# A change to a kernel

A Trainium2 kernel in Tile for eight cores. Each change is traced through the code before it is run; then its result is given, and at the end why.

## The inputs

From the reference program:

~~~python
D_MODEL = 1024
BATCH = 1
SEQ = 256
DEPTH = 2
N_HEADS = 8
HEAD_DIM = 64
QK_WIDTH = 2 * N_HEADS * HEAD_DIM
V_WIDTH = N_HEADS * 2 * HEAD_DIM
Q_BLOCK = 128
ATTN_SCALE = HEAD_DIM ** -0.5
CONV_WIDTH = 31
D_FF = 3584
N_EXPERTS = 8
TOP_K = 2
PLE_DIM = 256
N_EVEN = (DEPTH + 1) // 2
N_ODD = DEPTH // 2
NORM_EPS = 1e-6
LN_EPS = 1e-5
kernel_name = 'hybrid_diffattn_conformer_moe_ple'
~~~

The reference program's inputs, by name, type and shape, before any split over the cores:

~~~text
x: bfloat16 [1, 256, 1024]
p: bfloat16 [2, 1, 256, 256]
mix_norm_g: bfloat16 [2, 1024]
ffn_norm_g: bfloat16 [2, 1024]
attn_w_qkv: bfloat16 [1, 1024, 3072]
attn_w_o: bfloat16 [1, 1024, 1024]
attn_g_q: bfloat16 [1, 2, 64]
attn_g_k: bfloat16 [1, 2, 64]
attn_lam_q1: bfloat16 [1, 64]
attn_lam_k1: bfloat16 [1, 64]
attn_lam_q2: bfloat16 [1, 64]
attn_lam_k2: bfloat16 [1, 64]
attn_g_sub: bfloat16 [1, 128]
conv_w_pw1: bfloat16 [1, 1024, 2048]
conv_b_pw1: bfloat16 [1, 2048]
conv_w_dw: bfloat16 [1, 31, 1024]
conv_b_dw: bfloat16 [1, 1024]
conv_ln_g: bfloat16 [1, 1024]
conv_ln_b: bfloat16 [1, 1024]
conv_w_pw2: bfloat16 [1, 1024, 1024]
conv_b_pw2: bfloat16 [1, 1024]
ffn_w_gate: bfloat16 [1, 1024, 3584]
ffn_w_up: bfloat16 [1, 1024, 3584]
ffn_w_down: bfloat16 [1, 3584, 1024]
moe_w_router: bfloat16 [1, 1024, 8]
moe_b_router: bfloat16 [1, 8]
moe_w_gate: bfloat16 [1, 8, 1024, 3584]
moe_w_up: bfloat16 [1, 8, 1024, 3584]
moe_w_down: bfloat16 [1, 8, 3584, 1024]
ple_w_proj: bfloat16 [2, 256, 1024]
ple_norm_g: bfloat16 [2, 1024]
ple_gate_norm_g: bfloat16 [2, 1024]
ple_w_gate: bfloat16 [2, 1024, 1024]
~~~

## The kernel

This version passes the check below. Parts that the changes do not touch are left out, as marked.

~~~python
from concourse import mybir
import concourse.bass as bass
from concourse import dve_ops
C8 = ("core_a", "core_b", "hbm")
BF = mybir.dt.bfloat16
HF = mybir.dt.float16
I32 = mybir.dt.int32
U32 = mybir.dt.uint32
F32 = mybir.dt.float32
AF = mybir.ActivationFunctionType
OP = mybir.AluOpType
AX = mybir.AxisListType
GROUPS = [list(range(8))]
def input_shard_spec():
    return {
        "p": (None, None, C8, None),
        "conv_w_dw": (None, None, C8),
        "conv_b_dw": (None, C8),
# ... lines 19 to 26 left out
def kernel(tc, ins, outs):
    nc = tc.nc
    V, A, P, T, S = nc.vector, nc.scalar, nc.gpsimd, nc.tensor, nc.sync
    def dep(inst, on):
        tc.add_manual_dep(
            inst.ins, on.ins.name,
            mybir.DependencyInfo(mybir.DependencyClass.Sync, mybir.DependencyReason.DATA),
            reason="load after send",
# ... lines 35 to 41 stand in the diff
        YB = [ybp.tile([128, 512], F32, name=f"yb{i}") for i in range(4)]
        pid = S.partition_id()
# ... lines 44 to 65 stand in the diff
        S.dma_start(out=wo[:], in_=ins["attn_w_o"][0])
        x0 = sb.tile([128, 256], BF, name="x0")
        for j in range(4):
            S.dma_start(out=x0[32 * j:32 * j + 32, :], in_=ins["x"][0][bass.ds(pid * 32, 32), j * 256:(j + 1) * 256])
        g4_ = wk.tile([128, 2064], BF, name="g4", tag="ydst")
# ... lines 71 to 90 stand in the diff
            if gate_dep[0] is not None:
                dep(i, gate_dep[0])
        NB = 4
        W = []
        for i in range(NB):
            wg_ = sb.tile([128, 8 * 448 + 64], BF, name=f"wg{i}")
            wu_ = sb.tile([128, 8 * 448 + 64], BF, name=f"wu{i}")
            wd_ = sb.tile([128, 4, 1024], BF, name=f"wd{i}")
            P.memset(wg_[:, 3584:3648], 0.0)
            P.memset(wu_[:, 3584:3648], 0.0)
            P.memset(wd_[64:128, 3, :], 0.0)
            W.append((wg_, wu_, wd_))
        def load_ff(w, g, u, d, parts="gud"):
            wg, wu, wd = w
            if "g" in parts:
                load(wg[:, 0:3584].rearrange("p (k f) -> p k f", k=8), g.rearrange("(k p) f -> p k f", p=128))
            if "u" in parts:
                load(wu[:, 0:3584].rearrange("p (k f) -> p k f", k=8), u.rearrange("(k p) f -> p k f", p=128))
# ... lines 109 to 126 stand in the diff
                        pattern=[[-1, 128]], channel_multiplier=1)
        idh = sb.tile([128, 128], HF, name="idh")
        V.tensor_copy(out=idh[:], in_=ident[:])
        idf = sb.tile([128, 128], F32, name="idf")
        V.tensor_copy(out=idf[:], in_=ident[:])
        mask = sb.tile([128, 256], BF, name="mask")
        V.memset(mask[:], 0.0)
        P.affine_select(out=mask[:, 128:256], in_=mask[:, 128:256], compare_op=OP.is_ge, fill=-1e30, base=0,
                        pattern=[[-1, 128]], channel_multiplier=1)
        onesf = sb.tile([1, 128], F32, name="onesf")
        V.memset(onesf[:], 1.0)
        onesb = sb.tile([1, 128], BF, name="onesb")
# ... lines 139 to 144 stand in the diff
            t = sb.tile([n, 128], BF, name=nm)
            P.memset(t[:], 1.0)
            P.affine_select(out=t[:], in_=t[:], compare_op=OP.is_ge, fill=0.0, base=0, pattern=[[1, 128]],
                            channel_multiplier=-w)
            P.affine_select(out=t[:], in_=t[:], compare_op=OP.is_ge, fill=0.0, base=w - 1, pattern=[[-1, 128]],
                            channel_multiplier=w)
            return t
        iota = sb.tile([128, 513], HF, name="iota")
        P.iota(iota[:], pattern=[[1, 513]], base=0, channel_multiplier=0, allow_small_or_imprecise_dtypes=True)
        tri = sb.tile([128, 128], BF, name="tri")
        P.memset(tri[:], 1.0)
        P.affine_select(out=tri[:], in_=tri[:], compare_op=OP.is_gt, fill=0.0, base=0, pattern=[[1, 128]],
                        channel_multiplier=-1)
        ones = sb.tile([128, 128], BF, name="ones")
        P.memset(ones[:], 1.0)
# ... lines 160 to 162 left out
        V.tensor_reduce(out=e32[:], in_=idf[:].rearrange("p (j t) -> p t j", j=4), axis=AX.X, op=OP.add)
        m4 = sb.tile([128, 4, 32], F32, name="m4")
        V.tensor_scalar(out=m4[:], in0=e32[:].unsqueeze(1).to_broadcast([128, 4, 32]), scalar1=1.0 / 1024, scalar2=None, op0=OP.mult)
        e16 = sb.tile([128, 16], F32, name="e16")
        V.tensor_reduce(out=e16[:], in_=idf[:].rearrange("p (r t) -> p t r", r=8), axis=AX.X, op=OP.add)
        m8 = sb.tile([128, 8, 16], F32, name="m8")
        V.tensor_scalar(out=m8[:], in0=e16[:].unsqueeze(1).to_broadcast([128, 8, 16]), scalar1=1.0 / 1024, scalar2=None, op0=OP.mult)
        def sel(val, nm):
            t = sb.tile([128, 2, 32], BF, name=nm)
            V.memset(t[:], 0.0)
            for h in range(2):
                V.tensor_scalar(out=t[:, h, h * 16:(h + 1) * 16], in0=e16[:], scalar1=val, scalar2=None, op0=OP.mult)
            return t
        sel1 = sel(1.0, "sel1")
        selA = sel(16.0, "selA")
        def rsqrt(out, in_):
# ... lines 179 to 198 stand in the diff
            A.activation(out=junk[:], in_=x_all[:, b, :], func=AF.Square, accum_out=ss[:, b:b + 1])
        rs = wk.tile([128, 2], F32, name="rs")
# ... lines 201 to 218 stand in the diff
        A.activation(out=le[:], in_=ls[:], func=AF.Exp)
# ... lines 220 to 270 stand in the diff
            V.scalar_tensor_tensor(out=at[:, 0:n], in0=pe[:, 1, 0:n], scalar=rl[:, 1:2], in1=pe[:, 0, 0:n],
                                   op0=OP.mult, op1=OP.add)
            ap_ = ps([128, 2, 128], HF)
# ... lines 274 to 279 stand in the diff
        T.matmul(oTp[:, 128:256], lhsT=vv[:, 1, :], rhs=aT[:, 1, 128:256], start=False, stop=True)
        oT = sb.tile([128, 256], HF, name="oT")
        V.tensor_scalar(out=oT[:].rearrange("p (h s t) -> p s h t", h=2, s=8),
                        in0=oTp[:].rearrange("p (s h t) -> p s h t", s=8, h=2), scalar1=gs8[:, 0:1], scalar2=None, op0=OP.mult)
        osq = sb.tile([128, 256], BF, name="osq")
        A.activation(out=osq[:].rearrange("p (h s t) -> p s h t", h=2, s=8),
                     in_=oTp[:].rearrange("p (s h t) -> p s h t", s=8, h=2), func=AF.Square)
# ... lines 287 to 296 stand in the diff
                                                     rearrange="R (S t) h d -> S (R t) h d")
                gate_dep[0] = cc.last_trigger
                cc.wait_inc(cc.sems[0], inc, acquire=[dst[:]])
        def allgather(dst, src):
            with tc.collective(replica_groups=GROUPS, shared_outs=[dst[:]], sems=1) as cc:
                inc = cc.remote_dma_broadcast_einops(dst[:], src[:], remote_sem=cc.sems[0],
                                                     repeat="R (h t) d -> S (R t) h d", sizes={"h": 2})
                gate_dep[0] = cc.last_trigger
                cc.wait_inc(cc.sems[0], inc, acquire=[dst[:]])
        def reduce_q(ydst, s):
            xp = ps([128, 256])
            for j in range(4):
                for h in range(2):
                    T.matmul(xp[32 * j:32 * j + 32, :], lhsT=s[:, h, :], rhs=ydst[:, h, j * 256:(j + 1) * 256],
                             start=(h == 0), stop=(h == 1), tile_position=(0, 32 * j))
            return xp
        ysrc = wk.tile([128, 2, 1024], HF, name="ysrc", tag="ysrc")
        for h in range(2):
            for n in range(2):
                yp = ps([128, 512])
                T.matmul(yp[:], lhsT=oT[:, h * 128:(h + 1) * 128], rhs=wo[:, n * 512:(n + 1) * 512], start=True, stop=True)
                if n == 0:
# ... lines 319 to 334 stand in the diff
            T.matmul(gp_[:], lhsT=sel4[:], rhs=g4[:, 2 * i:2 * i + 2, :], start=True, stop=True)
            A.copy(out=gq[:, 2 * i:2 * i + 2, :], in_=gp_[:])
        lnp_ = ps([128, 2, 128])
# ... lines 338 to 343 stand in the diff
        def token_rstd(x):
            j_ = wk.tile([128, 256], BF, name="sqj")
            s1 = wk.tile([128, 1], F32, name="s1")
            A.activation(out=j_[:], in_=x[:], func=AF.Square, accum_out=s1[:])
            mp = ps([128, 1])
            T.matmul(mp[:], lhsT=m4[:].rearrange("p j t -> p (j t)"), rhs=s1[:], start=True, stop=True)
            r1 = wk.tile([128, 1], F32, name="r1")
            V.tensor_scalar(out=r1[:], in0=mp[:], scalar1=1e-6, scalar2=None, op0=OP.add)
            r2 = wk.tile([128, 1], F32, name="r2")
            rsqrt(r2[:], r1[:])
            return r2
        def ple_e(i):
            pp = ps([128, 2, 32], BF)
            for k in range(2):
                T.transpose(pp[:, k, :], p_own[:, i, k * 128:(k + 1) * 128], ident[0:32, 0:32])
            pT = wk.tile([128, 2, 32], BF, name="pT")
            V.tensor_copy(out=pT[:], in_=pp[:])
            ep = ps([128, 256])
            for j in range(4):
                for k in range(2):
                    T.matmul(ep[32 * j:32 * j + 32, :], lhsT=pT[:, k, :], rhs=wproj[:, i, k, j * 256:(j + 1) * 256],
                             start=(k == 0), stop=(k == 1), tile_position=(0, 32 * j))
            e_ = wk.tile([128, 256], F32, name="e_", tag="fa")
            V.tensor_scalar(out=e_[:], in0=ep[:], scalar1=1.0, scalar2=None, op0=OP.mult)
            r = token_rstd(e_)
            eh = sb.tile([128, 256], F32, name=f"eh{i}")
            V.scalar_tensor_tensor(out=eh[:], in0=e_[:], scalar=r[:, 0:1], in1=gq[:, PLE0 + i, :], op0=OP.mult, op1=OP.mult)
            V.tensor_scalar(out=eh[:], in0=eh[:], scalar1=0.5, scalar2=None, op0=OP.mult)
            return eh
        def normq(x, g, dt, r=None):
            r = r or token_rstd(x)
            h = wk.tile([128, 256], dt, name="hq" + str(dt)[-4:])
            V.scalar_tensor_tensor(out=h[:], in0=x[:], scalar=r[:, 0:1], in1=gq[:, g, :], op0=OP.mult, op1=OP.mult)
            return h
        def to_rows(h, dst, idn):
            for n in range(2):
                tp = ps([32, 512])
                for jj in range(2):
                    j = 2 * n + jj
                    T.matmul(tp[:, jj * 256:(jj + 1) * 256], lhsT=idn[:, 32 * j:32 * j + 32], rhs=h[:], start=True, stop=True)
                if n == 0:
                    V.tensor_copy(out=dst[:, 0:512], in_=tp[:])
                else:
                    A.copy(out=dst[:, 512:1024], in_=tp[:])
        def gather_T(src, dt, idn):
            hT = wk2.tile([128, 8, 256], dt, name="hT", tag="xs")
            for k2 in range(4):
                pt = ps([128, 2, 256], dt)
                for kk in range(2):
                    k = k2 * 2 + kk
                    for h in range(2):
                        T.transpose(pt[:, kk, h * 128:(h + 1) * 128], src[:, h, k * 128:(k + 1) * 128], idn[:])
                if k2 % 2 == 0:
                    V.tensor_copy(out=hT[:, k2 * 2:k2 * 2 + 2, :], in_=pt[:])
                else:
                    A.copy(out=hT[:, k2 * 2:k2 * 2 + 2, :], in_=pt[:])
            return hT
        h1s = wk.tile([32, 1024], HF, name="h1s", tag="hs")
        to_rows(normq(x1, FFN0, HF), h1s, idh)
# ... lines 403 to 409 stand in the diff
            wg, wu, wd = w
            act = wk2.tile([128, 4, 256], HF, name="act")
            for c, (f0, fn) in enumerate(FC):
                gp = ps([128, 256])
                up = ps([128, 256])
                for k in range(8):
                    T.matmul(gp[0:fn, :], lhsT=wg[:, k * 448 + f0:k * 448 + f0 + fn], rhs=hT[:, k, :], start=(k == 0), stop=(k == 7))
                for k in range(8):
                    T.matmul(up[0:fn, :], lhsT=wu[:, k * 448 + f0:k * 448 + f0 + fn], rhs=hT[:, k, :], start=(k == 0), stop=(k == 7))
                sl = wk2.tile([128, 256], F32, name="sl")
                A.activation(out=sl[0:fn, :], in_=gp[0:fn, :], func=AF.Silu)
                V.scalar_tensor_tensor(out=act[0:fn, c, :], in0=sl[0:fn, :], scalar=1.0 / 16, in1=up[0:fn, :],
                                       op0=OP.mult, op1=OP.mult)
            yp = YB
# ... lines 424 to 427 left out
                                 rhs=wd[0:fn, c, n * 512:(n + 1) * 512], start=(c == 0), stop=(c == 3))
            return yp
        def reduce_scatter(yp, dt, s):
            ysrc = wk.tile([128, 2, 1024], dt, name="ysrc", tag="ysrc")
            ydst = wk.tile([128, 2, 1024], dt, name="ydst", tag="ydst")
            for h in range(2):
                V.tensor_copy(out=ysrc[:, h, 0:512], in_=yp[h * 2][:])
# ... lines 435 to 442 stand in the diff
        xp = reduce_scatter(yp, HF, selA)
        load_e(1, "gu")
        x2 = wk.tile([128, 256], F32, name="x2", tag="xb")
        V.tensor_tensor(out=x2[:], in0=xp[:], in1=x1[:], op=OP.add)
        def q_matmul(xT, w):
            zp = ps([128, 256])
            for k in range(8):
# ... lines 450 to 453 left out
        def q_T(h, dt, idn):
            tp = ps([128, 2, 128], dt)
            for b in range(2):
                T.transpose(tp[:, b, :], h[:, b * 128:(b + 1) * 128], idn[:])
            xT = wk.tile([128, 4, 2, 32], dt, name="xT" + str(dt)[-4:])
            V.tensor_copy(out=xT[:].rearrange("p j b t -> p b j t"), in_=tp[:].rearrange("p b (j t) -> p b j t", j=4))
            return xT[:].rearrange("p j b t -> p (j b) t")
        def ple(i, x, w, eh, name, tag):
            zp = q_matmul(q_T(normq(x, GATE0 + i, HF), HF, idh), w)
            z = wk.tile([128, 256], F32, name="z", tag="fa")
            A.activation(out=z[:], in_=zp[:], func=AF.Tanh, scale=0.5)
            y = wk.tile([128, 256], F32, name=name, tag=tag)
            V.scalar_tensor_tensor(out=y[:], in0=z[:], scalar=1.0, in1=eh[:], op0=OP.add, op1=OP.mult)
            V.tensor_tensor(out=y[:], in0=y[:], in1=x[:], op=OP.add)
            return y
        x3 = ple(0, x2, gate0, eh0, "x3", "xa")
        h3s = wk.tile([32, 1024], HF, name="h3s", tag="hs")
        to_rows(normq(x3, MIX1, HF), h3s, idh)
        h3a = wk.tile([128, 2, 1024], HF, name="h3a", tag="ydst")
        allgather(h3a, h3s)
        load_e(1, "d")
        load_e(2, "gu")
        h3T = gather_T(h3a, HF, idh)
        dps = ps([128, 32], BF)
# ... lines 478 to 485 stand in the diff
        V.tensor_scalar(out=bgh[:], in0=vt[:, 11:12], scalar1=0.5, scalar2=None, op0=OP.mult)
        unat = sb.tile([128, 30 + 256], HF, name="unat")
        V.memset(unat[:, 0:30], 0.0)
        ap1 = ps([128, 256])
        gp1 = ps([128, 256])
        for j, pp in ((1, gp1), (0, ap1)):
            for k in range(8):
                T.matmul(pp[:], lhsT=pw1[:, k, j * 128:(j + 1) * 128], rhs=h3T[:, k, :], start=(k == 0), stop=(k == 7))
        tg = wk.tile([128, 256], F32, name="tg", tag="fa")
        A.activation(out=tg[:], in_=gp1[:], func=AF.Tanh, scale=0.5, bias=bgh[:, 0:1])
        a1 = wk.tile([128, 256], F32, name="a1", tag="fb")
        V.tensor_scalar(out=a1[:], in0=ap1[:], scalar1=vt[:, 10:11], scalar2=None, op0=OP.add)
        for h in range(2):
            V.scalar_tensor_tensor(
                out=unat[:, 30:286].rearrange("p (s h t) -> p s h t", s=8, h=2)[:, :, h, :],
                in0=tg[:, h * 128:(h + 1) * 128].rearrange("p (s t) -> p s t", s=8), scalar=1.0,
                in1=a1[:, h * 128:(h + 1) * 128].rearrange("p (s t) -> p s t", s=8), op0=OP.add, op1=OP.mult)
        cp = ps([128, 256])
        for k in range(31):
            T.matmul(cp[:], lhsT=diag[:, k, :], rhs=unat[:, k:k + 256], start=(k == 0), stop=(k == 30))
        cT = sb.tile([128, 2, 128], HF, name="cT")
        V.tensor_scalar(out=cT[:].rearrange("p h (s t) -> p s h t", s=8),
                        in0=cp[:].rearrange("p (s h t) -> p s h t", s=8, h=2),
                        scalar1=vt[:, 9:10], scalar2=None, op0=OP.add)
        c_src = sb.tile([128, 2, 128], HF, name="c_src")
        c_dst = sb.tile([128, 2, 128], HF, name="c_dst")
        csp = ps([128, 2, 128], HF)
        for h in range(2):
            T.transpose(csp[:, h, :], cT[:, h, :], idh[:])
# ... lines 515 to 521 stand in the diff
        for h in range(2):
            A.activation(out=cj[:], in_=c_dst[:, h, :], func=AF.Square, accum_out=st[:, 1, h:h + 1])
        lnp = ps([128, 2, 2])
        T.matmul(lnp[:], lhsT=m8[:].rearrange("p r t -> p (r t)"), rhs=st[:], start=True, stop=True)
        ln = sb.tile([128, 4, 2], F32, name="ln")
        V.tensor_copy(out=ln[:, 0, :], in_=lnp[:, 0, :])
        V.scalar_tensor_tensor(out=ln[:, 1, :], in0=ln[:, 0, :], scalar=-1.0, in1=ln[:, 0, :], op0=OP.mult, op1=OP.mult)
        V.scalar_tensor_tensor(out=ln[:, 1, :], in0=lnp[:, 1, :], scalar=1e-5, in1=ln[:, 1, :], op0=OP.add, op1=OP.add)
        rsqrt(ln[:, 2, :], ln[:, 1, :])
        un = wk.tile([128, 2, 128], F32, name="un", tag="fa")
        for h in range(2):
            V.tensor_scalar(out=un[:, h, :], in0=c_dst[:, h, :], scalar1=ln[:, 0, h:h + 1], scalar2=ln[:, 2, h:h + 1],
                            op0=OP.subtract, op1=OP.mult)
        V.tensor_tensor(out=un[:], in0=un[:], in1=lnq[:, 0:1, :].to_broadcast([128, 2, 128]), op=OP.mult)
        V.tensor_tensor(out=un[:], in0=un[:], in1=lnq[:, 1:2, :].to_broadcast([128, 2, 128]), op=OP.add)
        sw = wk.tile([128, 2, 128], HF, name="sw")
        A.activation(out=sw[:], in_=un[:], func=AF.Silu)
        swp = ps([128, 2, 128], HF)
        for h in range(2):
            T.transpose(swp[:, h, :], sw[:, h, :], idh[:])
        swT = wk.tile([128, 8, 2, 16], HF, name="swT")
        V.tensor_copy(out=swT[:].rearrange("p r h t -> p h r t"), in_=swp[:].rearrange("p h (r t) -> p h r t", r=8))
        x3b = wk.tile([128, 256], F32, name="x3b", tag="fb")
        V.tensor_tensor(out=x3b[:], in0=x3[:], in1=gq[:, BPW2, :], op=OP.add)
        x4p = q_matmul(swT[:].rearrange("p r h t -> p r (h t)"), pw2)
        x4 = wk.tile([128, 256], F32, name="x4", tag="xb")
        V.tensor_tensor(out=x4[:], in0=x4p[:], in1=x3b[:], op=OP.add)
        wrf = sb.tile([128, 8, 8], F32, name="wrf")
        A.copy(out=wrf[:], in_=wr[:])
        brp = ps([32, 8])
        T.matmul(brp[:], lhsT=onesb[:, 0:32], rhs=br[:], start=True, stop=True)
        brb = sb.tile([32, 8], F32, name="brb")
        V.tensor_copy(out=brb[:], in_=brp[:])
        h4f = normq(x4, FFN1, F32)
        h4b = wk.tile([128, 256], BF, name="h4b")
        A.copy(out=h4b[:], in_=h4f[:])
# ... lines 558 to 562 left out
        to_rows(h4b, h4s, ident)
        lg = sb.tile([32, 8], F32, name="lg")
        V.tensor_tensor(out=lg[:], in0=rp[:], in1=brb[:], op=OP.add)
        mx = sb.tile([32, 8], F32, name="mx")
        V.max(out=mx[:], in_=lg[:])
        w12 = sb.tile([32, 3], F32, name="w12")
        V.tensor_tensor(out=w12[:, 2:3], in0=mx[:, 0:1], in1=mx[:, 1:2], op=OP.subtract)
        A.activation(out=w12[:, 2:3], in_=w12[:, 2:3], func=AF.Tanh, scale=0.5)
        V.tensor_scalar(out=w12[:, 0:1], in0=w12[:, 2:3], scalar1=0.5, scalar2=0.5, op0=OP.mult, op1=OP.add)
        V.tensor_scalar(out=w12[:, 1:2], in0=w12[:, 2:3], scalar1=-0.5, scalar2=0.5, op0=OP.mult, op1=OP.add)
        ixu = sb.tile([32, 8], U32, name="ixu")
        V.max_index(out=ixu[:], in_max=mx[:], in_values=lg[:])
        ixf = sb.tile([32, 2], F32, name="ixf")
        V.tensor_copy(out=ixf[:], in_=ixu[:, 0:2])
        g1 = sb.tile([32, 8], F32, name="g1")
        V.tensor_scalar(out=g1[:], in0=iota[0:32, 0:8], scalar1=ixf[:, 0:1], scalar2=w12[:, 0:1], op0=OP.is_equal, op1=OP.mult)
        g2 = sb.tile([32, 8], F32, name="g2")
        V.tensor_scalar(out=g2[:], in0=iota[0:32, 0:8], scalar1=ixf[:, 1:2], scalar2=w12[:, 1:2], op0=OP.is_equal, op1=OP.mult)
        V.tensor_tensor(out=h4s[:, 1024:1032], in0=g1[:], in1=g2[:], op=OP.add)
        h4a = wk.tile([128, 2, 1032], BF, name="h4a", tag="ydst")
        allgather(h4a, h4s)
        load_e(3)
        gates = h4a[:, :, 1024:1032]
        m = sb.tile([128, 2, 8], BF, name="m")
        V.tensor_scalar(out=m[:], in0=gates, scalar1=0.0, scalar2=None, op0=OP.is_gt)
        cn8 = ps([8, 1])
        for h in range(2):
            T.matmul(cn8[:], lhsT=m[:, h, :], rhs=ones[:, 0:1], start=(h == 0), stop=(h == 1))
        cntp = ps([128, 8])
        for h in range(2):
            T.matmul(cntp[:], lhsT=ones[:], rhs=m[:, h, :], start=(h == 0), stop=(h == 1))
        posp = ps([128, 2, 8])
# ... lines 595 to 597 left out
        V.tensor_copy(out=cn8s[:], in_=cn8[:])
        cnb = sb.tile([8, 128], BF, name="cnb")
        V.tensor_scalar(out=cnb[:], in0=ones[0:8, :], scalar1=cn8s[:, 0:1], scalar2=None, op0=OP.mult)
# ... lines 601 to 603 left out
        V.tensor_scalar(out=ci[:, 0:8], in0=cntp[0:1, :], scalar1=1.0, scalar2=None, op0=OP.max)
        V.tensor_copy(out=ci[:, 8:16], in_=offp[0:1, :])
        posm = sb.tile([128, 2, 8], F32, name="posm")
        V.scalar_tensor_tensor(out=posm[:], in0=posp[:], scalar=1.0, in1=m[:], op0=OP.add, op1=OP.mult)
        WHY = "column sums of a 256-row 0/1 matrix with at most two ones in a row"
# ... lines 609 to 615 left out
        class Shapes:
            pass
# ... lines 618 to 625 left out
        def shape_regs(e):
            sh = []
            for eng, vals, full in ((T, cT_, False), (V, cV_, True), (A, cA_, True)):
                r = Shapes()
                shapes(eng, r, vals, full, e)
                sh.append(r)
            return sh
        SH = {}
        yT_ = wk.tile([128, 6144], BF, name="yT", tag="early")
        yT = yT_[:].rearrange("p (k s) -> p k s", k=8)
        G = sb.tile([128, 4, 256], BF, name="G")
        def moe_gather(e):
            SH[e] = shape_regs(e)
            rT, rV, rA = SH[e]
            pe_ = wk2.tile([128, 2, 256], BF, name="pe_")
            for h in range(2):
                V.tensor_scalar(out=pe_[:, h, :], in0=iota[:, 1:257], scalar1=posm[:, h, e:e + 1], scalar2=None, op0=OP.is_equal)
            xs = wk2.tile([128, 8, 256], BF, name="xs")
            for k2 in range(4):
                xp_ = ps([128, 2, 256])
                for kk in range(2):
                    k = 2 * k2 + kk
                    for h in range(2):
                        T.matmul(xp_[:, kk, :].shape_from_register(rT.s1), lhsT=h4a[:, h, k * 128:(k + 1) * 128],
                                 rhs=pe_[:, h, :].shape_from_register(rT.s1), start=(h == 0), stop=(h == 1))
                o_, i_ = xs[:, 2 * k2:2 * k2 + 2, :], xp_[:]
                if k2 % 2 == 0:
                    V.tensor_copy(out=o_.shape_from_register(rV.s2), in_=i_.shape_from_register(rV.s2))
                else:
                    A.activation(out=o_.shape_from_register(rA.s2), in_=i_.shape_from_register(rA.s2), func=AF.Copy)
            return xs
        def moe_act(e, xs):
            wg, wu, _ = ew[e]
            rT, rV, rA = SH[e]
            act = wk2.tile([128, 4, 256], BF, name="acte", tag="act")
            for c in range(4):
# ... lines 662 to 666 left out
                sl = wk2.tile([128, 256], F32, name="sl")
                A.activation(out=sl[:].shape_from_register(rA.s1), in_=gu[:, 0, :].shape_from_register(rA.s1), func=AF.Silu)
                V.custom_op(dve_ops.TENSOR_MUL_SAT, out=act[:, c, :].shape_from_register(rV.s1),
                            in0=sl[:].shape_from_register(rV.s1), in1=gu[:, 1, :].shape_from_register(rV.s1),
                            s0=3.3e38, s1=-3.3e38)
            return act
        def moe_down(e, act):
            wd = ew[e][2]
            rT, rV, rA = SH[e]
            for m2 in range(4):
                yp_ = YB[m2][:].rearrange("p (a b) -> p a b", a=2)
# ... lines 678 to 683 left out
                o_ = yT[:, 2 * m2:2 * m2 + 2, bass.ds(r.off, 256)]
# ... lines 685 to 687 left out
                else:
                    A.activation(out=o_, in_=i_, func=AF.Copy)
        def combine_weights():
            sl8 = sb.tile([128, 2, 8], F32, name="sl8")
            V.tensor_tensor(out=sl8[:], in0=offp[:].unsqueeze(1).to_broadcast([128, 2, 8]), in1=m[:], op=OP.mult)
            V.tensor_tensor(out=sl8[:], in0=sl8[:], in1=posm[:], op=OP.add)
            hl = sb.tile([128, 2, 4], F32, name="hl")
            V.tensor_reduce(out=hl[:, :, 0:1], in_=sl8[:], axis=AX.X, op=OP.max)
            V.tensor_reduce(out=hl[:, :, 1:2], in_=sl8[:], axis=AX.X, op=OP.add)
            V.tensor_tensor(out=hl[:, :, 1], in0=hl[:, :, 1], in1=hl[:, :, 0], op=OP.subtract)
            gw = sb.tile([128, 2, 8], F32, name="gw")
            V.tensor_tensor(out=gw[:], in0=sl8[:], in1=hl[:, :, 0:1].to_broadcast([128, 2, 8]), op=OP.is_equal)
            V.tensor_tensor(out=gw[:], in0=gw[:], in1=gates, op=OP.mult)
            V.tensor_reduce(out=hl[:, :, 2:3], in_=gw[:], axis=AX.X, op=OP.add)
            V.tensor_reduce(out=hl[:, :, 3:4], in_=gates, axis=AX.X, op=OP.add)
            V.tensor_tensor(out=hl[:, :, 3], in0=hl[:, :, 3], in1=hl[:, :, 2], op=OP.subtract)
            gt = wk.tile([128, 2, 2, 512], BF, name="gt", tag="ysrc")
            for h in range(2):
                for i in range(2):
                    V.tensor_scalar(out=gt[:, h, i, :], in0=iota[:, 1:513], scalar1=hl[:, h, i:i + 1],
                                    scalar2=hl[:, h, 2 + i:3 + i], op0=OP.is_equal, op1=OP.mult)
            for b2 in range(2):
                gp_ = ps([128, 2, 256])
                for bb in range(2):
                    b = 2 * b2 + bb
                    for h in range(2):
                        for i in range(2):
                            T.matmul(gp_[:, bb, h * 128:(h + 1) * 128], lhsT=gt[:, h, i, b * 128:(b + 1) * 128], rhs=ident[:],
                                     start=(i == 0), stop=(i == 1))
                V.tensor_copy(out=G[:, 2 * b2:2 * b2 + 2, :], in_=gp_[:])
# ... lines 718 to 733 stand in the diff
            for k in range(8):
                T.transpose(tp[:, k * 128:(k + 1) * 128], yT[:, k, b * 128:(b + 1) * 128], ident[:])
            yt = wk2.tile([128, 1024], BF, name="yt", tag="act")
            V.tensor_copy(out=yt[:, 0:512], in_=tp[:, 0:512])
            A.copy(out=yt[:, 512:1024], in_=tp[:, 512:1024])
            for h in range(2):
                for n in range(2):
                    T.matmul(yp[h * 2 + n][:], lhsT=G[:, b, h * 128:(h + 1) * 128], rhs=yt[:, n * 512:(n + 1) * 512],
# ... lines 742 to 744 left out
        V.tensor_tensor(out=x5[:], in0=xp[:], in1=x4[:], op=OP.add)
        x6 = ple(1, x5, gate1, eh1, "x6", "xb")
        x6b = wk.tile([128, 256], BF, name="x6b")
        V.tensor_copy(out=x6b[:], in_=x6[:])
        o6 = wk.tile([32, 1024], BF, name="o6", tag="hs")
        to_rows(x6b, o6, ident)
        o_all = wk.tile([128, 2, 1024], BF, name="o_all", tag="ydst")
        allgather(o_all, o6)
        ov = outs[0][0].rearrange("(r h t) d -> h r t d", r=8, h=2)
        for h in range(2):
            S.dma_start(out=ov[h], in_=o_all[:, h, :])
~~~

## The check

Each version is built for the chip and then run in the instruction-level simulator with its race detector on. The run must end, and the outputs must be finite and agree with the reference within bounds. A version can fail by a data race, a semaphore race, a deadlock, NaN or inf, wrong values, a read of memory that it has not written, or a refusal by the build. The simulator fills memory that was never written with NaN and refuses most reads of bytes that still belong to an earlier tile. Tile gives a tile its slot at its first write; tiles of one tag take their slots in the order in which the code first writes them, while other ready work may be reordered; a deadlock over slots is found when the kernel is built.

## Change 1, to the kernel above

~~~diff
--- before.py
+++ after.py
@@ -35,7 +35,6 @@
         )
     with tc.sbuf_pool(name="sb", bufs=1) as sb, tc.sbuf_pool(name="wk", bufs=1) as wk, \
             tc.sbuf_pool(name="wk2", bufs=2) as wk2, \
-            tc.sbuf_pool(name="sq", bufs=2) as sqp, \
             tc.psum_pool(name="ps", bufs=4) as psp, tc.psum_pool(name="yb", bufs=1) as ybp:
         def ps(shape, dt=F32):
             return psp.tile(shape, dt, name="ps", tag="ps")
@@ -44,22 +43,24 @@
         early = wk.tile([128, 6144], BF, name="early", tag="early")
         x_all = early[:, 0:2048].rearrange("p (b d) -> p b d", b=2)
         wqkv = early[:, 2048:5120].rearrange("p (k c) -> p k c", k=8)
-        S.dma_start(out=x_all, in_=ins["x"][0].rearrange("(b p) d -> p b d", p=128))
+        xs_ = ins["x"][0].rearrange("(b p) d -> p b d", p=128)
         wq_src = ins["attn_w_qkv"][0].rearrange("(k p) c -> p k c", p=128)
+        vec = sb.tile([16, 128], BF, name="vec")
+        row = sb.tile([1, 6, 128], BF, name="row")
+        A.preload_act_table_set("natural_log_exp_and_others")
+        S.dma_start(out=x_all[:, 0, :], in_=xs_[:, 0, :])
+        V.memset(vec[:], 0.0)
+        A.dma_start(out=vec[0:8, :], in_=ins["mix_norm_g"][0:1, :].rearrange("l (c p) -> (l c) p", p=128))
+        S.dma_start(out=x_all[:, 1, :], in_=xs_[:, 1, :])
         for j in range(3):
             S.dma_start(out=wqkv[:, :, j * 128:(j + 1) * 128],
                         in_=wq_src[:, :, bass.ds(pid * 128 + j * 1024, 128)])
-        vec = sb.tile([16, 128], BF, name="vec")
-        V.memset(vec[:], 0.0)
-        A.dma_start(out=vec[0:8, :], in_=ins["mix_norm_g"][0:1, :].rearrange("l (c p) -> (l c) p", p=128))
-        A.dma_start(out=vec[8:9, :], in_=ins["attn_g_sub"][:, :])
-        A.dma_start(out=vec[9:10, :], in_=ins["conv_b_dw"][:, :])
-        row = sb.tile([1, 2, 128], BF, name="row")
         A.dma_start(out=row[:, 0, :], in_=ins["attn_g_q"][:, :, :].rearrange("o c d -> o (c d)"))
         A.dma_start(out=row[:, 1, :], in_=ins["attn_g_k"][:, :, :].rearrange("o c d -> o (c d)"))
-        lam_in = sb.tile([1, 4, 64], BF, name="lam_in")
         for j, nm in enumerate(("attn_lam_q1", "attn_lam_k1", "attn_lam_q2", "attn_lam_k2")):
-            A.dma_start(out=lam_in[:, j, :], in_=ins[nm][:, :])
+            S.dma_start(out=row[:, 2 + j, 0:64], in_=ins[nm][:, :])
+        S.dma_start(out=vec[8:9, :], in_=ins["attn_g_sub"][:, :])
+        S.dma_start(out=vec[9:10, :], in_=ins["conv_b_dw"][:, :])
         S.dma_start(out=vec[10:12, :],
                     in_=ins["conv_b_pw1"][0].rearrange("(two c) -> two c", two=2)[:, bass.ds(pid * 128, 128)])
         wo = wk.tile([128, 1024], BF, name="wo", tag="hs")
@@ -71,20 +72,16 @@
         g4 = g4_[0:4, 0:2048].rearrange("j (v c) -> j v c", v=8)
         FFN0, FFN1, GATE0, GATE1, PLE0, PLE1, MIX1, BPW2 = range(8)
         for i, nm in ((0, "ffn_norm_g"), (2, "ple_gate_norm_g"), (4, "ple_norm_g")):
-            A.dma_start(out=g4[:, i:i + 2, :], in_=ins[nm][:, :].rearrange("l (j c) -> j l c", j=4))
-        A.dma_start(out=g4[:, 6, :], in_=ins["mix_norm_g"][1].rearrange("(j c) -> j c", j=4))
-        A.dma_start(out=g4[:, 7, :], in_=ins["conv_b_pw2"][0].rearrange("(j c) -> j c", j=4))
+            S.dma_start(out=g4[:, i:i + 2, :], in_=ins[nm][:, :].rearrange("l (j c) -> j l c", j=4))
+        S.dma_start(out=g4[:, 6, :], in_=ins["mix_norm_g"][1].rearrange("(j c) -> j c", j=4))
+        S.dma_start(out=g4[:, 7, :], in_=ins["conv_b_pw2"][0].rearrange("(j c) -> j c", j=4))
         ln8 = sb.tile([8, 2, 128], BF, name="ln8")
-        A.dma_start(out=ln8[:, 0, :], in_=ins["conv_ln_g"][0].rearrange("(r c) -> r c", r=8))
-        A.dma_start(out=ln8[:, 1, :], in_=ins["conv_ln_b"][0].rearrange("(r c) -> r c", r=8))
+        S.dma_start(out=ln8[:, 0, :], in_=ins["conv_ln_g"][0].rearrange("(r c) -> r c", r=8))
+        S.dma_start(out=ln8[:, 1, :], in_=ins["conv_ln_b"][0].rearrange("(r c) -> r c", r=8))
         p_own = sb.tile([32, 2, 256], BF, name="p_own")
-        A.dma_start(out=p_own[:], in_=ins["p"][:, 0].rearrange("l t d -> t l d"))
         dw_in = sb.tile([31, 128], BF, name="dw_in")
-        A.dma_start(out=dw_in[:], in_=ins["conv_w_dw"][0])
         wr = sb.tile([128, 8, 8], BF, name="wr")
-        A.dma_start(out=wr[:], in_=ins["moe_w_router"][0].rearrange("(k p) e -> p k e", p=128))
         br = sb.tile([1, 8], BF, name="br")
-        A.dma_start(out=br[:], in_=ins["moe_b_router"][:, :])
         gate_dep = [None]
         def load(out, in_):
             i = S.dma_start(out=out, in_=in_)
@@ -109,18 +106,25 @@
             if "d" in parts:
                 load(wd[:, 0:3, :], d[0:384, :].rearrange("(c p) n -> p c n", p=128))
                 load(wd[0:64, 3, :], d[384:448, :])
-        def load_sq(src, nm):
-            t = sqp.tile([128, 8, 1024], BF, name=nm, tag="sq")
+        SQ = [sb.tile([128, 8192], BF, name=f"sq{i}") for i in range(2)]
+        wd4 = sb.tile([128, 4, 1024], BF, name="wd4")
+        P.memset(wd4[64:128, 3, :], 0.0)
+        def load_sq(src, t):
+            v = t[:].rearrange("p (k c) -> p k c", k=8)
             sr = src.rearrange("(k p) c -> p k c", p=128)
             for h in range(2):
-                load(t[:, h * 4:h * 4 + 4, :], sr[:, h * 4:h * 4 + 4, :])
-            return t
-        ew = {e: W[(e + 1) % NB] for e in range(8)}
+                load(v[:, h * 4:h * 4 + 4, :], sr[:, h * 4:h * 4 + 4, :])
+            return v
+        ew = dict(zip(range(8), (W[1], W[2], W[3], W[0], (SQ[1][:, 0:3648], SQ[1][:, 3648:7296], wd4), W[1], W[2], W[3])))
         def load_e(e, parts="gud"):
             load_ff(ew[e], ins["moe_w_gate"][0, e], ins["moe_w_up"][0, e], ins["moe_w_down"][0, e], parts)
         ffw = W[0]
         load_ff(ffw, ins["ffn_w_gate"][0], ins["ffn_w_up"][0], ins["ffn_w_down"][0])
-        gate0 = load_sq(ins["ple_w_gate"][0], "gate0")
+        S.dma_start(out=p_own[:], in_=ins["p"][:, 0].rearrange("l t d -> t l d"))
+        S.dma_start(out=dw_in[:], in_=ins["conv_w_dw"][0])
+        S.dma_start(out=wr[:], in_=ins["moe_w_router"][0].rearrange("(k p) e -> p k e", p=128))
+        S.dma_start(out=br[:], in_=ins["moe_b_router"][:, :])
+        gate0 = load_sq(ins["ple_w_gate"][0], SQ[0])
         ident = sb.tile([128, 128], BF, name="ident")
         V.memset(ident[:], 0.0)
         P.affine_select(out=ident[:], in_=ident[:], compare_op=OP.not_equal, fill=1.0, base=0,
@@ -139,6 +143,8 @@
         V.memset(onesb[:], 1.0)
         inv128 = sb.tile([128, 1], BF, name="inv128")
         V.memset(inv128[:], 1.0 / 128)
+        eps6 = sb.tile([128, 1], F32, name="eps6")
+        V.memset(eps6[:], 1e-6)
         mhalf = sb.tile([128, 4], F32, name="mhalf")
         V.memset(mhalf[:], -0.5)
         def blocks(n, w, nm):
@@ -179,20 +185,18 @@
             n, m = in_.shape
             P.tensor_tensor(out=out, in0=in_, in1=mhalf[0:n, 0:m], op=OP.pow)
         vps = ps([128, 16], BF)
-        T.transpose(vps[:], vec[:], ident[0:16, 0:16])
+        T.transpose(vps[:, 0:8], vec[0:8, :], ident[0:8, 0:8])
         vt = sb.tile([128, 16], F32, name="vt")
-        V.tensor_copy(out=vt[:], in_=vps[:])
+        V.tensor_copy(out=vt[:, 0:8], in_=vps[:, 0:8])
         hT = wk2.tile([128, 8, 256], HF, name="hT", tag="xs")
-        for k2 in range(2):
-            pt = ps([128, 4, 256], BF)
-            for kk in range(4):
-                k = k2 * 4 + kk
-                for h in range(2):
-                    T.transpose(pt[:, kk, h * 128:(h + 1) * 128], x_all[:, h, k * 128:(k + 1) * 128], ident[:])
-                if kk % 2 == 0:
-                    V.tensor_scalar(out=hT[:, k, :], in0=pt[:, kk, :], scalar1=vt[:, k:k + 1], scalar2=None, op0=OP.mult)
-                else:
-                    A.activation(out=hT[:, k, :], in_=pt[:, kk, :], func=AF.Copy, scale=vt[:, k:k + 1])
+        for b in range(2):
+            pt = ps([128, 8, 128], BF)
+            for k in range(8):
+                T.transpose(pt[:, k, :], x_all[:, b, k * 128:(k + 1) * 128], ident[:])
+            V.tensor_tensor(out=hT[:, 0:4, b * 128:(b + 1) * 128], in0=pt[:, 0:4, :],
+                            in1=vt[:, 0:4].unsqueeze(2).to_broadcast([128, 4, 128]), op=OP.mult)
+            for k in range(4, 8):
+                A.activation(out=hT[:, k, b * 128:(b + 1) * 128], in_=pt[:, k, :], func=AF.Copy, scale=vt[:, k:k + 1])
         ss = wk.tile([128, 2], F32, name="ss")
         junk = wk.tile([128, 1024], BF, name="junk", tag="ysrc")
         for b in range(2):
@@ -201,18 +205,52 @@
         V.tensor_scalar(out=rs[:], in0=ss[:], scalar1=1.0 / 1024, scalar2=1e-6, op0=OP.mult, op1=OP.add)
         ems = wk.tile([128, 2], F32, name="ems")
         V.tensor_scalar(out=ems[:], in0=rs[:], scalar1=1e-6, scalar2=None, op0=OP.mult)
+        def lnexp(out, in_, **kw):
+            A.activation(out=out, in_=in_, func=AF.Ln, **kw)
+            A.activation(out=out, in_=out, func=AF.Exp, scale=-0.5)
         rs2 = wk.tile([128, 2], F32, name="rs2")
-        rsqrt(rs2[:], rs[:])
+        lnexp(rs2[:], rs[:])
         gq1 = wk.tile([1, 128], F32, name="gq1")
         V.scalar_tensor_tensor(out=gq1[:], in0=row[:, 0, :], scalar=0.125, in1=row[:, 1, :], op0=OP.mult, op1=OP.mult)
         gqp = ps([128, 128])
         T.matmul(gqp[:], lhsT=onesf[:], rhs=gq1[:], start=True, stop=True)
         gqk = sb.tile([128, 128], F32, name="gqk")
         V.tensor_copy(out=gqk[:], in_=gqp[:])
-        gs8 = sb.tile([128, 1], F32, name="gs8")
-        V.tensor_scalar(out=gs8[:], in0=vt[:, 8:9], scalar1=0.8, scalar2=None, op0=OP.mult)
+        qkT = sb.tile([128, 2, 256], HF, name="qkT")
+        vv = sb.tile([128, 2, 128], HF, name="vv")
+        qps = []
+        for b in range(2):
+            qp = ps([128, 384])
+            for k in range(8):
+                T.matmul(qp[:], lhsT=hT[:, k, b * 128:(b + 1) * 128], rhs=wqkv[:, k, :], start=(k == 0), stop=(k == 7))
+            qps.append(qp)
+        r4s, qns = [], []
+        for b in range(2):
+            sq = wk2.tile([128, 256], F32, name="sqqk", tag="sl")
+            A.activation(out=sq[:], in_=qps[b][:, 0:256], func=AF.Square)
+            s4 = wk2.tile([128, 4], F32, name="s4")
+            V.tensor_reduce(out=s4[:], in_=sq[:].rearrange("p (c d) -> p c d", c=4), axis=AX.X, op=OP.add)
+            r4 = wk2.tile([128, 4], F32, name="r4")
+            lnexp(r4[:], s4[:], scale=1.0 / 64, bias=ems[:, b:b + 1])
+            r4s.append(r4)
+        for b in range(2):
+            qp, r4 = qps[b], r4s[b]
+            qn = wk2.tile([128, 4, 64], HF, name="qn")
+            for c in range(2):
+                V.scalar_tensor_tensor(out=qn[:, c, :], in0=qp[:, c * 64:(c + 1) * 64], scalar=r4[:, c:c + 1],
+                                       in1=gqk[:, c * 64:(c + 1) * 64], op0=OP.mult, op1=OP.mult)
+            V.tensor_tensor(out=qn[:, 2:4, :], in0=qp[:, 128:256].rearrange("p (c d) -> p c d", c=2),
+                            in1=r4[:, 2:4].unsqueeze(2).to_broadcast([128, 2, 64]), op=OP.mult)
+            A.activation(out=vv[:, b, :], in_=qp[:, 256:384], func=AF.Copy, scale=rs2[:, b:b + 1])
+            tp = ps([128, 2, 128], HF)
+            for j in range(2):
+                T.transpose(tp[:, j, :], qn[:, 2 * j:2 * j + 2, :].rearrange("p c d -> p (c d)"), idh[:])
+            if b == 0:
+                V.tensor_copy(out=qkT[:, :, b * 128:(b + 1) * 128], in_=tp[:])
+            else:
+                A.copy(out=qkT[:, :, b * 128:(b + 1) * 128], in_=tp[:])
         lp = wk.tile([1, 2, 64], F32, name="lp")
-        V.tensor_tensor(out=lp[:], in0=lam_in[:, 0::2, :], in1=lam_in[:, 1::2, :], op=OP.mult)
+        V.tensor_tensor(out=lp[:], in0=row[:, 2:6:2, 0:64], in1=row[:, 3:6:2, 0:64], op=OP.mult)
         ls = wk.tile([1, 2], F32, name="ls")
         V.tensor_reduce(out=ls[:], in_=lp[:], axis=AX.X, op=OP.add)
         le = wk.tile([1, 2], F32, name="le")
@@ -220,51 +258,36 @@
         nl = wk.tile([1, 1], F32, name="nl")
         V.tensor_tensor(out=nl[:], in0=le[:, 1:2], in1=le[:, 0:1], op=OP.subtract)
         V.tensor_scalar(out=nl[:], in0=nl[:], scalar1=-0.2, scalar2=None, op0=OP.add)
-        lam_ps = ps([128, 1])
-        T.matmul(lam_ps[:], lhsT=onesf[:], rhs=nl[:], start=True, stop=True)
-        nlam = sb.tile([128, 1], F32, name="nlam")
-        V.tensor_copy(out=nlam[:], in_=lam_ps[:])
-        qkT = sb.tile([128, 2, 256], HF, name="qkT")
-        vv = sb.tile([128, 2, 128], HF, name="vv")
-        for b in range(2):
-            qp = ps([128, 384])
-            for k in range(8):
-                T.matmul(qp[:], lhsT=hT[:, k, b * 128:(b + 1) * 128], rhs=wqkv[:, k, :], start=(k == 0), stop=(k == 7))
-            sq = wk.tile([128, 256], F32, name="sqqk", tag="fa")
-            A.activation(out=sq[:], in_=qp[:, 0:256], func=AF.Square)
-            A.activation(out=vv[:, b, :], in_=qp[:, 256:384], func=AF.Copy, scale=rs2[:, b:b + 1])
-            s4 = wk.tile([128, 4], F32, name="s4")
-            V.tensor_reduce(out=s4[:], in_=sq[:].rearrange("p (c d) -> p c d", c=4), axis=AX.X, op=OP.add)
-            V.tensor_scalar(out=s4[:], in0=s4[:], scalar1=1.0 / 64, scalar2=ems[:, b:b + 1], op0=OP.mult, op1=OP.add)
-            r4 = wk.tile([128, 4], F32, name="r4")
-            rsqrt(r4[:], s4[:])
-            qn = wk2.tile([128, 4, 64], HF, name="qn")
-            for c in range(2):
-                V.scalar_tensor_tensor(out=qn[:, c, :], in0=qp[:, c * 64:(c + 1) * 64], scalar=r4[:, c:c + 1],
-                                       in1=gqk[:, c * 64:(c + 1) * 64], op0=OP.mult, op1=OP.mult)
-            V.tensor_tensor(out=qn[:, 2:4, :], in0=qp[:, 128:256].rearrange("p (c d) -> p c d", c=2),
-                            in1=r4[:, 2:4].unsqueeze(2).to_broadcast([128, 2, 64]), op=OP.mult)
-            tp = ps([128, 2, 128], HF)
-            for j in range(2):
-                T.transpose(tp[:, j, :], qn[:, 2 * j:2 * j + 2, :].rearrange("p c d -> p (c d)"), idh[:])
-            A.copy(out=qkT[:, :, b * 128:(b + 1) * 128], in_=tp[:])
         aT = sb.tile([128, 2, 256], HF, name="aT")
+        sps, rls, pes = [], [], []
         for b in range(2):
             n = 128 * (b + 1)
-            sp = [ps([128, 256]), ps([128, 256])]
+            sp = [YB[2 * b + c][:, 0:256] for c in range(2)]
             for c in range(2):
                 T.matmul(sp[c][:, 0:n], lhsT=qkT[c * 64:(c + 1) * 64, 0, b * 128:(b + 1) * 128],
                          rhs=qkT[c * 64:(c + 1) * 64, 1, 0:n], start=True, stop=False)
                 T.matmul(sp[c][:, 0:n], lhsT=ident[:], rhs=mask[:, 256 - n:256], start=False, stop=True)
+            sps.append(sp)
+        nlam = sb.tile([128, 1], F32, name="nlam")
+        lam_ps = ps([128, 1])
+        T.matmul(lam_ps[:], lhsT=onesf[:], rhs=nl[:], start=True, stop=True)
+        V.tensor_copy(out=nlam[:], in_=lam_ps[:])
+        for b in range(2):
+            n = 128 * (b + 1)
             nm = wk2.tile([128, 2], F32, name="nm")
             l2 = wk2.tile([128, 2], F32, name="l2")
             pe = wk2.tile([128, 2, 256], F32, name="pe", tag="act")
             for c in range(2):
-                V.tensor_reduce(out=nm[:, c:c + 1], in_=sp[c][:, 0:n], axis=AX.X, op=OP.max, negate=True)
-                A.activation(out=pe[:, c, 0:n], in_=sp[c][:, 0:n], func=AF.Exp, bias=nm[:, c:c + 1],
+                V.tensor_reduce(out=nm[:, c:c + 1], in_=sps[b][c][:, 0:n], axis=AX.X, op=OP.max, negate=True)
+                A.activation(out=pe[:, c, 0:n], in_=sps[b][c][:, 0:n], func=AF.Exp, bias=nm[:, c:c + 1],
                              accum_out=l2[:, c:c + 1])
+            rls.append(l2)
+            pes.append(pe)
+        for b in range(2):
+            n = 128 * (b + 1)
+            pe = pes[b]
             rl = wk2.tile([128, 2], F32, name="rl")
-            V.reciprocal(out=rl[:], in_=l2[:])
+            V.reciprocal(out=rl[:], in_=rls[b][:])
             V.tensor_tensor(out=rl[:, 1:2], in0=rl[:, 1:2], in1=nlam[:], op=OP.mult)
             V.tensor_scalar(out=pe[:, 0, 0:n], in0=pe[:, 0, 0:n], scalar1=rl[:, 0:1], scalar2=None, op0=OP.mult)
             at = wk2.tile([128, 256], HF, name="at")
@@ -274,6 +297,11 @@
             for kb in range(b + 1):
                 T.transpose(ap_[:, kb, :], at[:, kb * 128:(kb + 1) * 128], idh[:])
             A.copy(out=aT[:, 0:b + 1, b * 128:(b + 1) * 128], in_=ap_[:, 0:b + 1, :])
+        vp2 = ps([128, 16], BF)
+        T.transpose(vp2[:], vec[:], ident[0:16, 0:16])
+        V.tensor_copy(out=vt[:, 8:16], in_=vp2[:, 8:16])
+        gs8 = sb.tile([128, 1], F32, name="gs8")
+        V.tensor_scalar(out=gs8[:], in0=vt[:, 8:9], scalar1=0.8, scalar2=None, op0=OP.mult)
         oTp = ps([128, 256])
         T.matmul(oTp[:, 0:128], lhsT=vv[:, 0, :], rhs=aT[:, 0, 0:128], start=True, stop=True)
         T.matmul(oTp[:, 128:256], lhsT=vv[:, 0, :], rhs=aT[:, 0, 128:256], start=True, stop=False)
@@ -287,10 +315,8 @@
         osp = ps([128, 2])
         for h in range(2):
             T.matmul(osp[:, h:h + 1], lhsT=osq[:, h * 128:(h + 1) * 128], rhs=inv128[:], start=True, stop=True)
-        os_ = wk.tile([128, 2], F32, name="os")
-        V.tensor_scalar(out=os_[:], in0=osp[:], scalar1=1e-6, scalar2=None, op0=OP.add)
         ro = wk.tile([128, 2], F32, name="ro")
-        rsqrt(ro[:], os_[:])
+        lnexp(ro[:], osp[:], bias=eps6[:, 0:1])
         def alltoall(dst, src):
             with tc.collective(replica_groups=GROUPS, shared_outs=[dst[:]], sems=1) as cc:
                 inc = cc.remote_dma_broadcast_einops(dst[:], src[:], remote_sem=cc.sems[0],
@@ -319,16 +345,7 @@
                     V.tensor_scalar(out=ysrc[:, h, 0:512], in0=yp[:], scalar1=ro[:, h:h + 1], scalar2=None, op0=OP.mult)
                 else:
                     A.activation(out=ysrc[:, h, 512:1024], in_=yp[:], func=AF.Copy, scale=ro[:, h:h + 1])
-        ydst = wk.tile([128, 2, 1024], HF, name="ydst", tag="ydst")
-        alltoall(ydst, ysrc)
-        wproj_ = wk.tile([128, 6144], BF, name="wproj", tag="early")
-        wproj = wproj_[:, 0:4096].rearrange("p (i k c) -> p i k c", i=2, k=2)
-        for i in range(2):
-            load(wproj[:, i], ins["ple_w_proj"][i].rearrange("(k p) c -> p k c", p=128))
-        pw1 = sb.tile([128, 8, 256], BF, name="pw1")
-        pw1_src = ins["conv_w_pw1"][0].rearrange("(k p) c -> p k c", p=128)
-        for j in range(2):
-            load(pw1[:, :, j * 128:(j + 1) * 128], pw1_src[:, :, bass.ds(pid * 128 + j * 1024, 128)])
+        A.preload_act_table_set("silu_and_others")
         gq = sb.tile([128, 8, 256], BF, name="gq")
         for i in range(4):
             gp_ = ps([128, 2, 256])
@@ -338,6 +355,12 @@
         T.matmul(lnp_[:], lhsT=sel8[:], rhs=ln8[:], start=True, stop=True)
         lnq = sb.tile([128, 2, 128], BF, name="lnq")
         A.copy(out=lnq[:], in_=lnp_[:])
+        ydst = wk.tile([128, 2, 1024], HF, name="ydst", tag="ydst")
+        alltoall(ydst, ysrc)
+        wproj_ = wk.tile([128, 6144], BF, name="wproj", tag="early")
+        wproj = wproj_[:, 0:4096].rearrange("p (i k c) -> p i k c", i=2, k=2)
+        for i in range(2):
+            load(wproj[:, i], ins["ple_w_proj"][i].rearrange("(k p) c -> p k c", p=128))
         xp = reduce_q(ydst, sel1)
         x1 = wk.tile([128, 256], F32, name="x1", tag="xa")
         V.tensor_tensor(out=x1[:], in0=xp[:], in1=x0[:], op=OP.add)
@@ -403,7 +426,15 @@
         h1a = wk.tile([128, 2, 1024], HF, name="h1a", tag="ydst")
         allgather(h1a, h1s)
         h1T = gather_T(h1a, HF, idh)
-        pw2 = load_sq(ins["conv_w_pw2"][0], "pw2")
+        eh0 = ple_e(0)
+        eh1 = ple_e(1)
+        diag_ = wk.tile([128, 6144], BF, name="diag", tag="early")
+        diag = diag_[:, 0:31 * 128].rearrange("p (k c) -> p k c", k=31)
+        pw1 = diag_[:, 4096:6144].rearrange("p (k c) -> p k c", k=8)
+        pw1_src = ins["conv_w_pw1"][0].rearrange("(k p) c -> p k c", p=128)
+        for j in range(2):
+            load(pw1[:, :, j * 128:(j + 1) * 128], pw1_src[:, :, bass.ds(pid * 128 + j * 1024, 128)])
+        pw2 = load_sq(ins["conv_w_pw2"][0], SQ[1])
         load_e(0)
         FC = ((0, 128), (128, 128), (256, 128), (384, 64))
         def ffn(w, hT):
@@ -435,8 +466,6 @@
                 A.copy(out=ysrc[:, h, 512:1024], in_=yp[h * 2 + 1][:])
             alltoall(ydst, ysrc)
             return reduce_q(ydst, s)
-        eh0 = ple_e(0)
-        eh1 = ple_e(1)
         eh0 = ple_e(0)
         eh1 = ple_e(1)
         yp = ffn(ffw, h1T)
@@ -478,8 +507,8 @@
         T.transpose(dps[:, 0:31], dw_in[:], ident[0:31, 0:31])
         dwT = sb.tile([128, 31], F32, name="dwT")
         V.tensor_scalar(out=dwT[:], in0=dps[:, 0:31], scalar1=0.5, scalar2=None, op0=OP.mult)
-        diag_ = wk.tile([128, 6144], BF, name="diag", tag="early")
-        diag = diag_[:, 0:31 * 128].rearrange("p (k c) -> p k c", k=31)
+        eh0 = ple_e(0)
+        eh1 = ple_e(1)
         for k in range(31):
             P.tensor_scalar(out=diag[:, k, :], in0=ident[:], scalar1=dwT[:, k:k + 1], scalar2=None, op0=OP.mult)
         bgh = sb.tile([128, 1], F32, name="bgh")
@@ -515,7 +544,7 @@
         V.tensor_copy(out=c_src[:], in_=csp[:])
         alltoall(c_dst, c_src)
         load_e(2, "d")
-        gate1 = load_sq(ins["ple_w_gate"][1], "gate1")
+        gate1 = load_sq(ins["ple_w_gate"][1], SQ[0])
         st = wk.tile([128, 2, 2], F32, name="st")
         V.tensor_reduce(out=st[:, 0, :], in_=c_dst[:], axis=AX.X, op=OP.add)
         cj = wk.tile([128, 128], BF, name="cj")
@@ -718,16 +747,14 @@
         xs = moe_gather(0)
         acts = None
         for e in range(8):
-            if e >= NB - 1 and e + 0 < 8:
-                pass
             act = moe_act(e, xs)
             if e == 0:
                 combine_weights()
             if e < 7:
                 xs = moe_gather(e + 1)
             moe_down(e, act)
-            if 0 <= e + NB < 8:
-                load_e(e + NB)
+            if e < 3:
+                load_e(e + 5)
         yp = YB
         for b in range(4):
             tp = ps([128, 1024], BF)
~~~

### Trace

1. Hunks, in order.
- Pool `sq` is removed. The `x` load is split by `b`, `row` grows to `[1, 6, 128]`, and `lam_in` goes.
- Many loads move from `A` to `S`. `p_own`, `dw_in`, `wr` and `br` load later.
- `SQ[0]`, `SQ[1]` (16384 bytes each) and `wd4` (8192 bytes) are added in `sb`. `ew` is remapped, and `load_sq` takes a tile.
- `eps6` is added.
- `vec` is transposed in two parts, and `hT` is built per `b`.
- `lnexp` is added, and the q/k phase is split into three loops.
- Scores move to `YB`, and `nlam`, `gs8` and the `ro` computation move or change.
- The first `alltoall` moves behind `gq` and `lnq`.
- `diag_` and `pw1` share tag `early`, and there are now three pairs of `ple_e` calls.
- `gate1` goes to `SQ[0]`, and the expert loop loads `e + 5` for `e < 3`.

2. Vectors. `V.memset(vec[:], 0.0)` covers 16 rows, and the DMAs fill 0:8, 8:9, 9:10 and 10:12. The first transpose reads `vec[0:8, :]` with an 8x8 identity and `vt[:, 0:8]` is copied. The second transposes all 16 rows into `vp2`, and `vt[:, 8:16]` is copied before `gs8` reads column 8. Uses of `vt` 9 to 11 come later still. `row[:, 2:6:2, 0:64]` gives j=2,4 (q1, q2) and `row[:, 3:6:2, 0:64]` gives 3,5 (k1, k2). Only columns 0:64 of those rows are written and only those are read. This agrees with the old `lam_in` strides.

3. `hT`. For b=0, `pt` is 8x128 BF, 2048 bytes, one bank. V multiplies k 0..3 by broadcast `vt`, with one PSUM input and one SBUF input, which is legal. A handles k 4..7. Trip b=1 fills the other 128 columns, so all 8x256 are written. V and A both read `pt`'s bank; Tile serializes same-bank pairs of engines.

4. `lnexp`. Ln then Exp with scale -0.5 gives x to the power -0.5. `s4/64 + ems` is the old expression, moved into scale and bias. `osp + eps6` replaces `os_`. `ln` and `exp` share the set named in the preload, and the Trainium skill's page "ScalarE: Activation LUTs" says a back-end pass puts in the loads that are needed, so a preload cannot select a wrong table. Values are positive, so there is no NaN.

5. PSUM slots in the q/k phase. `gqp`, `qp0`, `qp1`, `tp0`, `tp1` rotate over four slots. `gqp` is released by the `gqk` copy, so `tp1` finds a slot without waiting on itself. `sqqk` has two `sl` slots; `qn`, `s4` and `r4` have two each. The loops keep two `pe` (tag `act`, two slots) and two `l2`. Nothing needs a third.

6. Scores. b=0 uses `YB[0]`, `YB[1]` and b=1 uses `YB[2]`, `YB[3]`, each its own bank. Each group is `start=True` and then the mask matmul with `start=False`, and no other group opens in that bank. The later `ffn` writes `YB` after the Exp reads, and Tile tracks those accesses. No collision is seen.

7. Does `diag_` take `early` while `wproj` is still needed? Order written: first `ple_e` pair, pw1 load (first write of `diag_`), second pair before `ffn`, third pair after `dwT`. The release of `wproj` depends on all its accessors, hence on the third pair. So the pw1 load waits for that. Does the third pair need pw1? Its inputs are `pT`, `wproj`, `gq`, tag `fa` (last held by `z`), and the slots `eh0`/`eh1`, whose old holder is read by `x3`. That chain runs through `ffn`, `gate0` and the collectives, never `pw1`. The first `pw1` reader is `ap1`/`gp1`, after the third pair. Other S loads are ready work that may go ahead. There is no slot cycle, only a late pw1.

8. `diag` uses columns 0:3968 and `pw1` uses 4096:6144, so they are disjoint and end at 6144.

9. Weight buffers. `SQ[0]` holds `gate0`, last read in `ple(0, ...)`, and `gate1` is loaded afterwards. `SQ[1]` holds `pw2`, read by `q_matmul(..., pw2)`. `ew`: 0→W1, 1→W2, 2→W3, 3→W0, 4→(`SQ[1]`, `SQ[1]`, `wd4`), 5→W1, 6→W2, 7→W3. 3648 + 3648 = 7296, within 8192.

10. Who loads each expert? Printed calls are `load_e(0)`, `load_e(1, "gu")`, `load_e(1, "d")`, `load_e(2, "gu")`, `load_e(2, "d")` and `load_e(3)`. In the loop, e=0 calls `load_e(5)`, e=1 `load_e(6)`, e=2 `load_e(7)`, and e=3..7 call nothing. The set is {0,1,2,3,5,6,7}. Before, `load_e(e + NB)` at e=0 loaded 4. Is expert 4 loaded elsewhere? No hunk adds `load_e(4)`. The left-out lines are unchanged, and the passing code already loaded 4 in the loop. So nothing loads it.

11. What does e=4 read? `moe_act(4)` reads `wg, wu` in `SQ[1]`, which hold `pw2`: finite, but the wrong weights. `moe_down(4)` takes `wd = ew[e][2]`, which is `wd4`. The only write under that name is `P.memset(wd4[64:128, 3, :], 0.0)`. Rows 0:128 of chunks 0..2 and rows 0:64 of chunk 3 have no writer. `wd4` is its own `sb` tile with one slot, so no other tile lends it data. The counts are at least 1 (`scalar1=1.0 ... OP.max`), so expert 4 is not skipped for an empty group. The exact matmul lines of `moe_down` are left out, but their weight operand is `wd`.

12. Consequence: the matmul for e=4 meets NaN fill, which would go through `YB` into `yT`, G's contraction, `x5` and the output. The read of unwritten bytes comes before any comparison of values.

13. Space. Against the old version: +8192 for `wd4`, -4096 for `pw1`, about +512 for `row` with `lam_in` gone, and a few small tiles. Several tiles are in left-out lines, so the total against about 208 KiB cannot be formed. It stays a small risk of a refusal.

14. The moved `alltoall`: `ydst` shares its tag with `g4_`, whose last readers are the `gq` matmuls, now placed before it. The order is sound. The loads that follow it depend on its trigger.

15. Weighing. The missing load for expert 4 is certain on every schedule; the space question is only possible. Forecast: the version should fail, first by the read of never-written `wd4` in `moe_down(4)`, which might also be reported as NaN; the stale `pw2` data in `SQ[1]` would only add wrong values behind it.

Verdict before the run: it reads memory that it has not written, or goes out of bounds (chance of passing: 4 in 100).

### Result

The version read memory that it had not written, or went out of bounds.

~~~text
concourse.bass_interp.WorkerFailure: Worker process crashed during simulation: 1 (exit code 1), 2 (exit code 1), 3 (exit code 1), 4 (exit code 1), 5 (exit code 1), 6 (exit code 1), 7 (exit code 1), 8 (exit code 1)
Worker 1 raised RuntimeError: Attempt to read data for sbuf tensor wd4_181 (id: 31) accessed memory that's uninitialized
(The other workers' errors are in this exception's `raised`, and on stderr.)
~~~

## Trying a fix

Steps 10 and 11 found this: the message's `wd4_181` is the `wd4` that `ew` gives expert 4, and no call loads it. The repair has to supply `load_e(4)` after the `x4p` matmul, the last reader of `pw2` in `SQ[1]`; beside `load_e(3)` does that.

~~~diff
--- before.py
+++ after.py
@@ -612,4 +612,5 @@
         allgather(h4a, h4s)
         load_e(3)
+        load_e(4)
         gates = h4a[:, :, 1024:1032]
         m = sb.tile([128, 2, 8], BF, name="m")
~~~

All three weights of expert 4 are now written before its matmuls, and Tile makes the `SQ[1]` load wait for the `pw2` reads. Columns 3584:3648 and 7232:7296 keep finite `pw2` data, which likely reaches only rows that meet the zeros of `wd4[64:128, 3, :]`. No space is added. A later fault, such as values moved by `lnexp`, may have been hidden, but the run had already reached expert 4, so a pass is likely. Chance of passing: 88 in 100.

The patched version passed the check.

The run confirms that `load_e(4)` beside `load_e(3)` cures the fault: expert 4 now uses its own weights, and the rest of the change stays as it was. Nothing later was hidden behind it in the simulator; the patched version was not run on a chip. The remark about the padding columns rests partly on left-out matmul lines, as its "likely" says. The pass does not prove each hunk alone.

## Why change 1 failed

Every byte that a matmul reads as its weights, as here in `wd4`, must first have been written; the check lists a read of memory that the version has not written among the ways to fail. Before the change `load_e(e + NB)`, with `NB = 4`, loaded expert 4 on trip 0 of the loop, into `W[1]`; the new index starts at 5, no printed call took its place, and `ew` now gives expert 4 the new tile `wd4`. On a chip, too, expert 4 would multiply by `pw2` data for gate and up and by leftover SBUF bytes for down, giving wrong output (not run).

The trace in hindsight. The forecast was right, by the true cause. Steps 10 and 11 decided it, and both hold. The matmul lines of `moe_down` are left out; the message confirms that `wd4` is read. The patched version differs from the failing one only by `load_e(4)` and passed, so the doubts of step 7 (a slot cycle) and step 13 (space) did not come true. The NaN path of step 12 was not reached, since the read was refused first. Step 7 is wrong in one detail: `x3` reads only the old `eh0`, and the old `eh1` has no reader outside `ple_e`; its conclusion is not affected.

To carry over. When a change remaps which buffers the experts use and alters the prefetch index, list the expert numbers loaded by every call, before and inside the loop, and check that each one and each new buffer has a writer before its first read.
